# A change to a kernel

A Trainium2 kernel in Tile. Each change is traced through the code before it is run; then its result is given, and at the end why.

## The inputs

From the reference program:

~~~python
D_MODEL = 1024
BATCH = 1
SEQ = 256
DEPTH = 2
N_A_LAYERS = DEPTH // 2
N_B_LAYERS = DEPTH - N_A_LAYERS
HEAD_DIM = 64
RWKV_HEADS = D_MODEL // HEAD_DIM
DECAY_LORA = 64
AAA_LORA = 64
GATE_LORA = 160
ATTN_HEADS = D_MODEL // HEAD_DIM
KV_HEADS = 4
GROUP = ATTN_HEADS // KV_HEADS
WINDOW = 128
BLOCK = 128
D_FF = 2816
CONV_WIDTH = 3
RMS_EPS = 1e-6
GN_EPS = 64e-5
NEG_INF = -1e30
N_MIXERS = 2
CHUNK = 128
GMLP_WIDTH = 2 * D_MODEL
GMLP_GROUPS = 8
GMLP_GROUP_DIM = GMLP_WIDTH // GMLP_GROUPS
FOX_HEAD_DIM = 64
FOX_HEADS = D_MODEL // FOX_HEAD_DIM
FOX_WIDTH = FOX_HEADS * FOX_HEAD_DIM
Q_BLOCK = 128
D_FF_2 = 4 * D_MODEL
N_GMLP = (DEPTH + 1) // 2
N_FOX = DEPTH // 2
LN_EPS = 1e-5
_drawn_inputs = setup_inputs
def setup_inputs(seed=0):
    out = dict(first_inputs(seed))
    for name, value in second_inputs(seed + 1).items():
        if name != "x":
            out[name + "_2"] = value
    return out
def setup_inputs(seed=0):
    import zlib
    import numpy as np
    out = dict(_drawn_inputs(seed))
    spreads = {}
    factors = {'w_decay1': 8.0,
     'w_decay2': 8.0,
     'sinks': 5.565,
     'conv_b': 3.408,
     'gmlp_ln_g_2': 8.0,
     'gmlp_ln_b_2': 8.0,
     'fox_q_g_2': 30.947,
     'fox_k_g_2': 33.54,
     'mix_norm_g_2': 5.824,
     'mlp_norm_g_2': 3.805}
    for name, (base, spread) in spreads.items():
        noise = np.random.default_rng([zlib.crc32(name.encode()), seed]).standard_normal(out[name].shape)
        drawn = base * np.exp(spread * noise) if base else spread * noise
        out[name] = __import__('jax').numpy.asarray(drawn.astype(out[name].dtype))
    for name, factor in factors.items():
        out[name] = (out[name] * factor).astype(out[name].dtype)
    return out
~~~

## The kernel

This version passes the check below. Parts that the changes do not touch are left out, as marked.

~~~python
from contextlib import nullcontext, ExitStack
import numpy as np
import concourse.bass as bass
import concourse.tile as tile
from concourse import mybir
from concourse._compat import with_exitstack
F32 = mybir.dt.float32
F32R = mybir.dt.float32r
AF = mybir.ActivationFunctionType
ALU = mybir.AluOpType
PSUM = bass.MemoryType.PSUM
P = 128
# ... lines 13 to 36 left out
def _order(n_up, per, n_dn, lag, tail, front=True):
# ... lines 38 to 42 left out
    for u in range(n0, n_up):
        seq.append(('U', u))
        while d < n_dn - tail and (u + 1) * per >= 2 * (d + 1) + lag:
            seq.append(('D', d))
# ... lines 47 to 53 left out
def tile_net(ctx: ExitStack, tc: tile.TileContext, x_in, wst, lora1, lora2, cvec, cons, rows, sinks, w_s, foxf, out, dbg=None):
# ... lines 55 to 57 left out
    npool = ctx.enter_context(tc.tile_pool(name='npool', bufs=1))
    ps = ctx.enter_context(tc.tile_pool(name='ps', bufs=4, space=PSUM))
    def psum(name, tag='pp'):
        return ps.tile([P, 512], F32, tag=tag, name=name)
# ... lines 62 to 76 left out
    W = {'mm': [], 'own': {}, 'late': {}, 'fold': {}, 'gate': 0, 'gap': None, 'rawp': None, 'raw': 0, 'cyc': [], 'lim': 0, 'cap': 0, 'dma': 0, 'cv': 0, 'u': 0, 'base': 0}
# ... lines 78 to 88 left out
    def split(upto):
        while W['cv'] < min(upto, W['lim']):
            i = W['cv']
            fetch(i + 1)
            r = raws.pop(i)
            pool, n = W['cyc'][(i - W['base']) % len(W['cyc'])]
            if i in W['own']:
                hl = W['own'].pop(i)(f'hl{i}')
                hi, lo = (hl[:, 0:2048], hl[:, 2048:4096])
            else:
                hi = pool.tile([P, 2048], F32R, tag='hi', name=f'hi{i}', bufs=n)
                lo = pool.tile([P, 2048], F32R, tag='lo', name=f'lo{i}', bufs=n)
            if i in W['late']:
                V.tensor_copy(hi[0:1, 0:2048:SPL], W['late'].pop(i).to_broadcast([1, 2048 // SPL]))
            if W['gate']:
                W['gate'] -= 1
                V.tensor_copy(hi[0:1, 0:2 * SPL:SPL], W['gap'].to_broadcast([1, 2]))
            if i in W['fold']:
                g, w = W['fold'].pop(i)
                for j, q in enumerate(range(0, 2048, w)):
                    A.activation(hi[:, q:q + w], r[:, q:q + w], AF.Copy, scale=g[:, j:j + 1])
                    V.scalar_tensor_tensor(out=lo[:, q:q + w], in0=r[:, q:q + w], scalar=g[:, j:j + 1], in1=hi[:, q:q + w].bitcast(F32), op0=ALU.mult, op1=ALU.subtract)
            else:
                for q in range(0, 2048, SPL):
                    A.copy(hi[:, q:q + SPL], r[:, q:q + SPL])
                    pe_ = G if {57: 12, 58: 12, 59: 12}.get(i, 0) >> q // SPL & 1 else V
                    pe_.tensor_tensor(out=lo[:, q:q + SPL], in0=r[:, q:q + SPL], in1=hi[:, q:q + SPL].bitcast(F32), op=ALU.subtract)
            units[i] = (hi, lo)
            W['cv'] += 1
            fetch(i + 1 + W['raw'])
    def unit(ahead=None):
        i = W['u']
        W['u'] += 1
        split(min(i + (len(W['cyc']) if ahead is None else ahead), W['cap']))
        return units.pop(i)
    def weights(cyc, lim):
        W.update(cyc=cyc, lim=lim, base=W['cv'])
# ... lines 126 to 132 left out
    def mm3(o, lh, ll, rh, rl, start, stop):
        W['mm'].append(PE.matmul(o, lhsT=lh, rhs=rh, start=start, stop=False))
# ... lines 135 to 137 left out
    def rsqrt(pool, out, ss, scale, eps_i, w, nm, bias=None):
# ... lines 139 to 148 left out
    def grow(key, gate=None):
        g = npool.tile([P, D], F32, tag='grow', name=f'g_{key}', bufs=2)
# ... lines 151 to 155 left out
    def ssq_half(src, h, nm, st):
        jk = npool.tile([P, 512], F32, tag='junk', name=f'jk_{nm}{h}', bufs=1)
        ss = npool.tile([P, 1], F32, tag=f'ss{h}', name=f'ss_{nm}{h}', bufs=2)
        A.activation(jk, src, AF.Square, accum_out=ss)
        st[h] = ss
        if h == 0:
            bb = npool.tile([P, 1], F32, tag='bb', name=f'bb_{nm}', bufs=2)
            V.tensor_scalar(out=bb, in0=ss, scalar1=4.0 / D, scalar2=4e-06, op0=ALU.mult, op1=ALU.add)
            st['b'] = bb
    def ssq_fin(st, nm, rs=None):
        if rs is None:
            rs = npool.tile([P, 1], F32, tag='rsq', name=f'rsq_{nm}', bufs=3)
        rsqrt(npool, rs, st[1], 1.0 / D, 0, 1, nm, bias=st['b'])
        return rs
    def rms_of_x(t, nm, rs=None, ms4=None):
# ... lines 171 to 176 left out
    def rms_rows(pool, nm):
# ... lines 178 to 180 left out
        for t in range(2):
            rs, ms4 = (pool.tile([P, 1], F32, name=f'{n_}{t}_{nm}') for n_ in ('rs', 'ms'))
            rms_of_x(t, nm, rs, ms4)
            rss.append(rs)
            mss.append(ms4)
        def rows_go():
            for t in range(2):
                b = npool.tile([P, 512], F32, tag='xn', name=f'rb_{nm}{t}', bufs=3)[:, 0:P]
# ... lines 189 to 193 left out
    def to_T(t, rs, g, nm, hi=None, lo=None, full=None):
        for hf in range(2):
            sl = slice(hf * 512, hf * 512 + 512)
            raw = g is None and rs is None
            xn = xt[t][:, sl] if raw else npool.tile([P, 512], F32, tag='xn', name=f'xn_{nm}{t}{hf}', bufs=3)
            if raw:
                pass
            elif full is not None or g is None:
                V.tensor_scalar_mul(xn, xt[t][:, sl], rs)
            elif rs is None:
                V.tensor_tensor(out=xn, in0=xt[t][:, sl], in1=g[:, sl], op=ALU.mult)
            else:
                V.scalar_tensor_tensor(out=xn, in0=xt[t][:, sl], scalar=rs, in1=g[:, sl], op0=ALU.mult, op1=ALU.mult)
            pt = psum(f'pt_{nm}{t}{hf}')
            for k in range(4):
                PE.transpose(pt[:, k * P:(k + 1) * P], xn[:, k * P:(k + 1) * P], ident)
# ... lines 210 to 220 left out
    def prep(key, norm=True, fold=False):
        o = {}
        def go(t):
            if t == 0:
                o['X'] = xhl(xp, f'X_{key}', bufs=1)
            rs = rms_of_x(t, key) if norm else None
            o[t] = rs
            to_T(t, rs, o['g'], key, *o['X'])
        def front(t):
            if t == 0:
                o['hl'] = [unit(ahead=1) for _ in range(2)]
            tsl = slice(t * P, t * P + P)
            XH, XL = o['X']
            pt = o['pt', t] = psum(f'F_{key}_{t}')
            for u, (hi, lo) in enumerate(o['hl']):
                h3 = hi.rearrange('p (k c) -> p k c', k=4)
                l3 = lo.rearrange('p (k c) -> p k c', k=4)
                for kk in range(4):
                    k = u * 4 + kk
                    mm3(pt, XH[:, k, tsl], XL[:, k, tsl], h3[:, kk, :], l3[:, kk, :], k == 0, k == KD - 1)
        o['key'] = key
        o['load'] = lambda: o.update(g=None if fold else grow(key))
        o['go'] = go
        o['front'] = front
        return o
    def xhl(pool, nm, k=KD, tag='XH', bufs=2):
        hl = pool.tile([P, 2, k, T], F32R, tag=tag, name=f'{nm}_x', bufs=bufs)
        XP[nm] = hl
        return (hl[:, 0], hl[:, 1])
    def modeA_unit(XH, XL, nm, ahead=None):
        hi, lo = unit(ahead)
        h3 = hi.rearrange('p (k c) -> p k c', k=KD)
        l3 = lo.rearrange('p (k c) -> p k c', k=KD)
        pt = psum(nm)
        for f in range(2):
            fs = slice(f * P, f * P + P)
            for k in range(KD):
                mm3(pt[:, f * T:(f + 1) * T], h3[:, k, fs], l3[:, k, fs], XH[:, k, :], XL[:, k, :], k == 0, k == KD - 1)
        return pt
    def unit_parts(X2, nm):
        hi, lo = unit()
        h3 = hi.rearrange('p (k c) -> p k c', k=KD)
        l3 = lo.rearrange('p (k c) -> p k c', k=KD)
        pts = []
        for f in range(2):
            fs = slice(f * P, f * P + P)
            pt = psum(f'{nm}_{f}')
            W['mm'].append(PE.matmul(pt, lhsT=h3[:, 0, fs], rhs=X2[:, :, 0, :], start=True, stop=False))
            for k in range(KD):
                W['mm'].append(PE.matmul(pt[:, 0:T], lhsT=l3[:, k, fs], rhs=X2[:, 0, k, :], start=False, stop=False))
            for k in range(1, KD):
                PE.matmul(pt, lhsT=h3[:, k, fs], rhs=X2[:, :, k, :], start=False, stop=k == KD - 1)
            pts.append(pt)
        return pts
    def whole(out, pt):
        A.copy(out, pt[:, T:2 * T])
        V.tensor_tensor(out=out, in0=pt[:, 0:T], in1=out, op=ALU.add)
    def modeB_wide(XH, XL, nm):
        pts = [psum(f'{nm}_{t}') for t in range(2)]
        for u in range(2):
            hi, lo = unit()
            h3 = hi.rearrange('p (k c) -> p k c', k=4)
            l3 = lo.rearrange('p (k c) -> p k c', k=4)
            for kk in range(4):
                k = u * 4 + kk
                for t in range(2):
                    tsl = slice(t * P, t * P + P)
                    mm3(pts[t], XH[:, k, tsl], XL[:, k, tsl], h3[:, kk, :], l3[:, kk, :], k == 0, k == KD - 1)
        return pts
    def front_A(pool, pre, nm):
        pz = [psum(f'{nm}T{i}') for i in range(2)]
        for t in range(2):
            z = pool.tile([P, 512], F32, tag='zt', name=f'{nm}z{t}', bufs=1)
            A.copy(z, pre['pt', t])
            for i in range(4):
                o_ = i % 2 * T + t * P
# ... lines 297 to 303 stand in the diff
        l4 = lo.rearrange('p (k h c) -> p k h c', k=2, h=2)
        for kk in range(2):
            xh, xl = xs(u, kk, t)
            for h in hs:
                mm3(acc[t][h], xh, xl, h4[:, kk, h, :], l4[:, kk, h, :], u == 0 and kk == 0, u == nu - 1 and kk == 1)
    def pre_sqrt(after):
        q = npool.tile([1, 1], F32, tag='psq', name='psq', bufs=1)
        A.activation(q, after, AF.Sqrt, bias=epst[0:1, 0:1], scale=0.0)
    def down_tail(acc, xs, us, nu, done, nxt):
        hls = [unit(ahead=len(us) + 2 - i) for i in range(len(us))]
        ga = {'kvg': 12, 'mx0': 12, 'ml1': 9, 'ml0': 9, 'mx1': 9, 'n12': 9}.get(nxt['key'] if nxt else '', 99)
# ... lines 315 to 320 stand in the diff
            for h in range(2):
                for hl, u in list(zip(hls, us))[0 if t else -1:]:
                    down_go(acc, xs, hl, u, nu, t, (h,))
                if t * h and nxt is not None:
                    if ga < 99:
                        with tc.high_priority(), tc.issue_after(W['mm'][ga - 13].ins):
                            nxt['go'](0)
                    nxt['front'](0)
                with tc.high_priority():
                    done(t, h, acc[t])
            if nxt is not None and (t or ga >= 99):
                with tc.high_priority():
                    nxt['go'](t)
        if nxt is not None:
            W.update(gate=1, gap=nxt['X'][1][0:1, KD - 1, T - 1:T])
            nxt['front'](1)
    def down(xs, nm, done, tail, nxt, acc=None, u0=0):
        nu = KD // 2
        acc = acc or newacc(nm)
        for u in range(u0, nu - tail):
            hl = unit()
            for t in range(2):
                down_go(acc, xs, hl, u, nu, t)
        down_tail(acc, xs, list(range(nu - tail, nu)), nu, done, nxt)
    def kslices(XH, XL):
        return lambda u, kk, t: (XH[:, 2 * u + kk, t * P:(t + 1) * P], XL[:, 2 * u + kk, t * P:(t + 1) * P])
    def post_norm_res(g, nm):
        st = [{}, {}]
        ag = [[None, None], [None, None]]
        def done(t, h, acc):
            sl = slice(h * 512, (h + 1) * 512)
            ssq_half(acc[h], h, f'p{nm}{t}', st[t])
            a_ = npool.tile([P, 512], F32, tag='xn', name=f'ag_{nm}{t}{h}', bufs=3)
            V.tensor_tensor(out=a_, in0=acc[h], in1=g[:, sl], op=ALU.mult)
            ag[t][h] = a_
            if h == 1:
                rs = ssq_fin(st[t], f'p{nm}{t}')
                for q in range(2):
                    sq = slice(q * 512, (q + 1) * 512)
                    V.scalar_tensor_tensor(out=xt[t][:, sq], in0=ag[t][q], scalar=rs, in1=xt[t][:, sq], op0=ALU.mult, op1=ALU.add)
        return done
    def res(t, h, acc):
        sl = slice(h * 512, (h + 1) * 512)
        V.tensor_tensor(out=xt[t][:, sl], in0=acc[h], in1=xt[t][:, sl], op=ALU.add)
    def dump(i):
        if dbg is not None:
            for t in range(2):
                nc.gpsimd.dma_start(dbg[i, t * P:(t + 1) * P, :], xt[t])
    pinned = [None]
    def pin(*fs):
        for f in fs:
            ins = nc.cur_bb.bb.instructions
            n = len(ins)
            f()
            for i in nc.cur_bb.bb.instructions[n:]:
                if i.engine == mybir.EngineType.PE:
                    if pinned[0] is not None:
                        tc.add_manual_dep(i, pinned[0].name, mybir.DependencyInfo(mybir.DependencyClass.NoSync, mybir.DependencyReason.DATA), reason='pin')
                    pinned[0] = i
    def rwkv(nxt):
        with tc.tile_pool(name='rw', bufs=1) as wp:
            def t2k(nm):
                return wp.tile([P, 512], F32, tag='t2k', name=nm, bufs=5)
            EC = wp.tile([P, KD, 4], F32, name='EC')
            bns = wp.tile([P, 2, H], F32, name='bns')
            oka = wp.tile([P, 32], F32, name='oka')[:, 0:KD]
            HX = wp.tile([P, 4128], F32, tag='H', name='HX')[:, 0:KD * (2 * T + 1)].rearrange('p (k t) -> p k t', k=KD)
            hT, xx = (HX[:, :, 0:T + 1], HX[:, :, T + 1:2 * T + 1])
            V.memset(hT[:, :, 0:1], 0.0)
            g00 = cv[:, CV['n00']:CV['n00'] + 8]
            nc.sync.dma_start(cs[:, 0:P], cons[:, 0:P])
            nc.sync.dma_start(cv, cvec)
            l1 = wp.tile([P, 2, KD, 128], F32, tag='AR', name='l1')
# ... lines 394 to 398 left out
            def wload(upto):
                while len(kw) < upto:
                    u = len(kw)
                    tag = ('hi', 'lo')[u % 2] if u % 6 < 4 else 'raw'
                    kw.append(w0.tile([P, 2048], F32, tag=tag, name=f'kw{u}', bufs=2))
# ... lines 404 to 411 left out
            for t in range(2):
                with tc.high_priority():
                    rs = rms_of_x(t, 'n00')
                    if t == 1:
                        q = npool.tile([1, 1], F32, tag='psq', name='pth', bufs=1)
# ... lines 417 to 428 left out
            def proj(nm, u, X):
                w3 = kw[u].rearrange('p (k c) -> p k c', k=KD)
                pts, mms = ([psum(f'{nm}_{f}')[:, 0:T] for f in range(2)], [])
                for f in range(2):
                    for k in range(KD):
                        mms.append(PE.matmul(pts[f], lhsT=w3[:, k, f * P:(f + 1) * P], rhs=X[:, k, :], start=k == 0, stop=k == KD - 1))
# ... lines 435 to 447 left out
            for k in range(0, KD, 3):
                n = min(3, KD - k)
                g_ = npool.tile([P, 512], F32, tag='xn', name=f'l1g{k}', bufs=3)[:, 0:n * 160].rearrange('p (k c) -> p k c', c=160)
# ... lines 451 to 477 left out
            for m in range(4):
                ls = t2k(f'ls{m}')
# ... lines 480 to 507 left out
            def k_mm(u, f):
                w3 = kw[u].rearrange('p (k c) -> p k c', k=KD)
                pk = psum(f'pk{u}_{f}')[:, 0:T]
                for k in range(KD):
                    PE.matmul(pk, lhsT=w3[:, k, f * P:(f + 1) * P], rhs=XK[:, k, :], start=k == 0, stop=k == KD - 1)
                if f == 0:
                    kst[u] = (t2k(f'kkr{u}'), t2k(f's1_{u}'))
# ... lines 515 to 524 left out
            def k_nrm(u):
# ... lines 526 to 538 left out
                nb = t2k(f'nb{u}')
                A.copy(nb.rearrange('p (h x) -> p h x', h=8), nr.unsqueeze(2).to_broadcast([P, 8, 64]))
                kn.append((kkr, nb))
# ... lines 542 to 549 left out
            def r_mm(u, f):
                w3 = kw[4 + u].rearrange('p (k c) -> p k c', k=KD)
                pt = psum(f'pr{u}_{f}')[:, 0:T]
# ... lines 553 to 564 left out
            XX = []
            def pm_(c, hf):
                tp, pc = (c // 2, c % 2)
                if tp not in Ms:
                    Ms[tp] = wp.tile([P, 2, 16, P], F32, tag='EH'[tp], name=f'M{tp}')
                M = Ms[tp]
# ... lines 571 to 579 left out
                if hf:
                    if not XX:
                        XX.append(wp.tile([P, 2, 32, 32], F32, tag='kt', name='XDL'))
                    for q in (2, 3) if pc == 0 else (0, 1):
                        qs = slice(q * 32, q * 32 + 32)
                        A.copy(XX[0][qs, 0, tp * 16:tp * 16 + 16, :], M[qs, pc, :, qs])
# ... lines 586 to 588 left out
            def v_mm(t, a, b):
                for n in range(a, b):
                    hf, k = (n // KD, n % KD)
                    if k == 0:
                        pvs[t, hf] = psum(f'pv{hf}_{t}')
# ... lines 594 to 597 left out
                pin(Vm(0, 0, 2), B(3), M_(2, 1), M_(3, 1), Vm(0, 2, 3), M_(0, 0), M_(0, 1), Vm(0, 3, 4), M_(1, 0), M_(1, 1), Vm(0, 4, 16))
                V.tensor_copy(bns, pb[:, 0:2 * H].rearrange('p (t h) -> p t h', t=2))
            XDL, = XX
            XD, XI = (XDL[:, 0], XDL[:, 1])
            with tc.high_priority():
                TL = wp.tile([P, 32, 32], F32, tag='av', name='TL')
                V.transpose(out=XI, in_=XD.rearrange('p s t -> p t s'))
                G.memset(TL, 0.0)
                G.memset(TL.rearrange('p i j -> p (i j)')[:, 0::33], 1.0)
                for j in range(31):
                    n = 31 - j
                    tm = wp.tile([P, 256], F32, tag='mix', name=f'tm{j}', bufs=4)
                    tv = tm[:, 0:n * (j + 1)].rearrange('p (i c) -> p i c', c=j + 1)
                    V.tensor_tensor(out=tv, in0=XI[:, j + 1:32, j:j + 1].to_broadcast([P, n, j + 1]), in1=TL[:, j:j + 1, 0:j + 1].to_broadcast([P, n, j + 1]), op=ALU.mult)
                    V.tensor_tensor(out=TL[:, j + 1:32, 0:j + 1], in0=TL[:, j + 1:32, 0:j + 1], in1=tv, op=ALU.add)
                TtD, TnD = (XD, XI)
                V.transpose(out=TnD.rearrange('p s j -> p j s'), in_=TL.rearrange('p i j -> p j i'))
                chain = V.transpose(out=TtD.rearrange('p s i -> p i s'), in_=TL)
            def kT_(c):
                for hf in range(2):
                    pk = psum(f'pkt{c}{hf}', 'acc')
                    ksl = KB[:, hf * 4:hf * 4 + 4, c * P:(c + 1) * P]
                    for jj in range(4):
                        PE.transpose(pk[:, jj * P:(jj + 1) * P], ksl[:, jj, :], ident)
                    A.copy(ksl, pk.rearrange('p (j x) -> p j x', j=4))
            vs_ = XRK.rearrange('p a k t -> p a (k t)')
            vc = vs_[:, 0].rearrange('p (t d) -> p t d', t=2)
            mn_ = wp.tile([P, 2, H], F32, name='mn')
            mns = [mn_[:, t] for t in range(2)]
            nmn = wp.tile([P, 32], F32, name='nmn')[:, 0:H]
            def v_out(t):
                if t == 0:
                    for h in range(H):
                        A.activation(vc[:, 0, h * DH:(h + 1) * DH], pvs[0, h // 8][:, h % 8 * DH:(h % 8 + 1) * DH], AF.Copy, accum_out=mns[0][:, h:h + 1])
                    A.mul(nmn, mns[0], -1.0 / DH)
                    A.mul(mns[0], mns[0], 1.0 / DH)
                    for h in range(H):
                        A.activation(vc[:, 0, h * DH:(h + 1) * DH], vc[:, 0, h * DH:(h + 1) * DH], AF.Identity, bias=nmn[:, h:h + 1])
                else:
                    for hf in range(2):
                        V.tensor_reduce(out=mns[1][:, hf * 8:hf * 8 + 8], in_=pvs[1, hf].rearrange('p (h x) -> p h x', h=8), op=ALU.add, axis=mybir.AxisListType.X)
                    V.tensor_scalar_mul(mns[1], mns[1], 1.0 / DH)
                    for hf in range(2):
                        V.tensor_tensor(out=vc[:, 1, hf * 512:(hf + 1) * 512].rearrange('p (h x) -> p h x', h=8), in0=pvs[1, hf].rearrange('p (h x) -> p h x', h=8), in1=mns[1][:, hf * 8:hf * 8 + 8].unsqueeze(2).to_broadcast([P, 8, 64]), op=ALU.subtract)
            gg = {}
            def g_mm(t):
                pg = psum(f'pg{t}', 'acc')[:, 0:160]
                for k in range(KD):
                    PE.matmul(pg, lhsT=xg[:, k, t * P:(t + 1) * P], rhs=l1g[k], start=k == 0, stop=k == KD - 1)
                if t == 0:
                    gg['s'] = npool.tile([P, D], F32, tag='grow', name='ggs', bufs=2)[:, 0:512].rearrange('p (t c) -> p t c', t=2)
                A.activation(gg['s'][:, t, 0:160], pg, AF.Sigmoid)
                A.copy(gg['s'][:, t, 160:192], gg['s'][:, t, 128:160])
            def g_T():
                pt = psum('pgT', 'acc')
                for t in range(2):
                    PE.transpose(pt[:, t * P:(t + 1) * P], gg['s'][:, t, 0:P], ident)
                    PE.transpose(pt[0:64, T + t * P:T + (t + 1) * P], gg['s'][:, t, P:P + 64], ident)
                gg['T'] = npool.tile([P, D], F32, tag='grow', name='ggT', bufs=2)[:, 0:512]
                A.copy(gg['T'][:, 0:T], pt[:, 0:T])
                A.copy(gg['T'][0:64, T:2 * T], pt[0:64, T:2 * T])
                pre_sqrt(gg['T'][0:1, 0:1])
            gt = wp.tile([P, KD, T], F32, tag='gt', name='gt')
            def gt_mm(i):
                pgs = [psum(f'pgt{i}{b}', 'acc') for b in range(2)]
                for m in range(2):
                    for b in range(2):
                        f = 4 * i + 2 * m + b
                        PE.matmul(pgs[b][:, m * T:(m + 1) * T], lhsT=l2g[:, 0, f * P:(f + 1) * P], rhs=gg['T'][:, 0:T], start=True, stop=False)
                    for b in range(2):
                        f = 4 * i + 2 * m + b
                        qs = slice(b * 32, b * 32 + 32)
                        PE.matmul(pgs[b][:, m * T:(m + 1) * T], lhsT=l2g[qs, 1, f * P:(f + 1) * P], rhs=gg['T'][qs, T:2 * T], start=False, stop=True)
                for b in range(2):
# ... lines 672 to 678 stand in the diff
                    for s0, s1_, pc in qq:
                        PE.matmul(pgm[s1_, s * 32:(s + 1) * 32], lhsT=Ms[tp][s0, pc, s, s1_], rhs=TnD[s0, tp * 16 + s, :], start=True, stop=True)
                for (s0, s1_, pc), cp in zip(qq, (A.copy, V.tensor_copy)):
                    ctx_['gm'] = cp(gms[tp][s1_, :], pgm[s1_, :])
            def tt_base(tp):
                sl = slice(tp * 16, tp * 16 + 16)
                for s0, s1_, pc in qq:
                    G.memset(Tt[s1_, sl, 0], 0.0)
                    G.tensor_copy(Tt[s0, sl, 0], TtD[s0, sl])
                    G.tensor_copy(Tt[s1_, sl, 1], TtD[s1_, sl])
            def wm_mm(tp):
                pwm = psum(f'pwm{tp}', 'acc')
                for s in range(16):
                    for s0, s1_, pc in qq:
                        PE.matmul(pwm[s0, s * 32:(s + 1) * 32], lhsT=gms[tp][s1_, s * 32:(s + 1) * 32], rhs=TtD[s1_, tp * 16 + s, :], start=True, stop=True)
                for (s0, s1_, pc), cp in zip(qq, (A.copy, V.tensor_copy)):
                    ctx_['tt'] = cp(Tt[s0, tp * 16:tp * 16 + 16, 1, :], pwm[s0, :].rearrange('p (s x) -> p s x', s=16))
            K_, Gm, Gt = ((lambda *a, f=f: lambda: f(*a)) for f in (kT_, g_mm, gt_mm))
            with tc.high_priority():
                pin(K_(0), K_(1), K_(2))
                v_out(0)
                pin(Vm(1, 0, 16), Gm(0))
            W.update(dma=12, cv=12, u=12, base=12, cap=12)
            fetch(12 + RAW_B)
            VT = [vc]
            SBt = vs_[:, 1].rearrange('p (a b j e x) -> p a b j e x', a=2, b=2, j=4, e=2)
            with tc.issue_after(chain.ins):
                G.memset(SBt, 0.0)
            RHs = wp.tile([P, 2, 2, 8, 64], F32, tag='RH', name='RHs')
            for pc in range(2):
                G.memset(RHs[(0, 64)[pc]:(64, 128)[pc], pc], 0.0)
            SE, yts = ([None, None], {})
            ctx_, yk = {}, {}
            def geo(c):
                r0, a0 = (0, 64) if c % 2 == 0 else (64, 0)
                return (c // 2, c % 2, slice(c * P, (c + 1) * P), r0, a0, slice(r0, r0 + 64), slice(a0, a0 + 64))
            def vsl(hf):
                return slice(hf * 512, hf * 512 + 512)
            def yview(c, hf, rs_):
                return yts[c // 2, hf][rs_].rearrange('p (j e x) -> p e j x', j=4, e=2)
            def c_pre(c, hf):
                t, pc, csl, r0, a0, rs_, as_ = geo(c)
                if pc == 0:
                    yts[t, hf] = npool.tile([P, 512], F32, tag='junk' if t * hf else 'xn', name=f'yt{t}{hf}', bufs=1 if t * hf else 3)
                UV, RH = (t2k(f'UV{c}{hf}').rearrange('p (s x) -> p s x', s=8), RHs[:, pc, hf])
                G.memset(UV[as_], 0.0)
                if 1:
                    A.copy(UV[rs_].rearrange('p (e j) x -> p e j x', e=2), vc[rs_, t, vsl(hf)].rearrange('p (j e x) -> p e j x', j=4, e=2))
                ctx_[c, hf] = (UV, RH)
            def c_k(c, hf, s):
                t, pc, csl, r0, a0, rs_, as_ = geo(c)
                if s == 0:
                    yk[c, hf] = psum(f'yk{c}{hf}')
                PE.matmul(yk[c, hf][as_, s * 64:(s + 1) * 64], lhsT=Ms[t][:, pc, hf * 8 + s, a0:a0 + 64], rhs=ctx_[c, hf][0][:, s, :], start=s == 0, stop=c == 0 and s == 7)
            def rh(c, hf):
                t, pc, csl, r0, a0, rs_, as_ = geo(c)
                ctx_['r', hf] = (A.copy, V.tensor_copy)[hf](ctx_[c, hf][1][as_], yk[c, hf][as_].rearrange('p (s x) -> p s x', s=8))
            def c_a(c, hf):
                t, pc, csl, r0, a0, rs_, as_ = geo(c)
                Sp = SBt[:, hf, (c + 1) % 2]
                y4 = yk[c, hf].rearrange('p (e j x) -> p e j x', e=2, j=4)
                for jj in range(4):
                    for o_, p_ in ((a0, as_), (r0, rs_)):
                        PE.matmul(y4[p_, :, jj, :], lhsT=AR[:, hf * 4 + jj, c * P + o_:c * P + o_ + 64], rhs=Sp[:, jj, :, :], start=o_ == r0 and jj == 0, stop=o_ == a0 and jj == 3)
                rh(c, hf)
            def c_b(c, hf):
                t, pc, csl, r0, a0, rs_, as_ = geo(c)
                UV, RH = ctx_[c, hf]
                pu = psum(f'pu{c}{hf}', 'acc')
                for s in range(8):
                    PE.matmul(pu[as_, s * 64:(s + 1) * 64], lhsT=Tt[:, t * 16 + hf * 8 + s, :, :].rearrange('p c x -> p (c x)'), rhs=RH[:, s, :], start=True, stop=True)
                    if 0 < c < 3:
                        c_k(c + 1, hf, s)
                ctx_['u', hf] = ctx_['u', c, hf] = (V.tensor_copy, A.copy)[hf](UV[as_], pu[as_, :].rearrange('p (s x) -> p s x', s=8))
            def c_s(c, hf):
                UV, RH = ctx_[c, hf]
                Sn = SBt[:, hf, c % 2]
                psn = psum(f'psn{c}{hf}', 'acc')
                for jj in range(4):
                    for e in range(2):
                        es_ = slice(e * 64, e * 64 + 64)
                        PE.matmul(psn[es_, jj * 64:(jj + 1) * 64], lhsT=KB[:, hf * 4 + jj, c * P + e * 64:c * P + e * 64 + 64], rhs=UV[:, e * 4 + jj, :], start=True, stop=True)
                for e in range(2):
                    es_ = slice(e * 64, e * 64 + 64)
                    p3 = psn[es_, 0:256].rearrange('p (j x) -> p j x', j=4)
                    if c > 0:
                        ctx_['s'] = V.tensor_tensor(out=Sn[es_, :, e, :], in0=p3, in1=SE[hf][es_], op=ALU.add)
                    else:
                        ctx_['s'] = V.tensor_copy(Sn[es_, :, e, :], p3)
                if c < 2:
                    se = wp.tile([P, 4, 64], F32, tag='mix', name=f'SE{c}{hf}', bufs=4)
                    for e in range(2):
                        es_ = slice(e * 64, e * 64 + 64)
                        ecb = EC[es_, hf * 4:hf * 4 + 4, c + 1:c + 2].to_broadcast([64, 4, 64])
                        ctx_['e', c] = G.tensor_tensor(out=se[es_], in0=Sn[es_, :, e, :], in1=ecb, op=ALU.mult)
                    SE[hf] = se
            def c_y(c, hf):
                t, pc, csl, r0, a0, rs_, as_ = geo(c)
                UV, RH = ctx_.pop((c, hf))
                for s in range(8):
                    PE.matmul(yk[c, hf][rs_, s * 64:(s + 1) * 64], lhsT=Ms[t][:, pc, hf * 8 + s, r0:r0 + 64], rhs=UV[:, s, :], start=c == 0 and s == 0, stop=s == 7)
                ctx_['y', c, hf] = (V.tensor_copy if c == 3 and hf else A.copy)(yview(c, hf, rs_), yk.pop((c, hf))[rs_].rearrange('p (e j x) -> p e j x', e=2, j=4))
            Y = []
            def bonus(t, ps=(None, None)):
                mb = wp.tile([P, 32], F32, tag='mb', name=f'mb{t}', bufs=1)[:, 0:H]
                G.tensor_tensor(out=mb, in0=mns[t], in1=bns[:, t], op=ALU.mult)
                for p_, an in enumerate(ps):
                  with tc.issue_after(an.ins) if an else nullcontext():
                   for h in range(8 * p_, 8 * p_ + 8):
                    hs_ = vc[:, t, h * DH:(h + 1) * DH]
                    ctx_['b'] = A.activation(hs_, hs_, AF.Identity, bias=mb[:, h:h + 1], scale=bns[:, t, h:h + 1])
            def gn(t):
                vr = wp.tile([P, H], F32, tag='vr', name=f'vr{t}', bufs=2)
                for hf in range(2):
                    sq = t2k(f'gsq{t}{hf}')
                    ctx_['sq'] = A.activation(sq, yts[t, hf], AF.Square)
                    V.tensor_reduce(out=vr[:, hf * 8:hf * 8 + 8], in_=sq.rearrange('p (h x) -> p h x', h=8), op=ALU.add, axis=mybir.AxisListType.X)
                rs = wp.tile([P, H], F32, tag='grs', name=f'grs{t}', bufs=2)
                rsqrt(wp, rs, vr, 1.0 / DH, 1, H, f'gn{t}')
                for hf in range(2):
                    y3 = yts[t, hf].rearrange('p (h x) -> p h x', h=8)
                    V.tensor_tensor(out=y3, in0=y3, in1=rs[:, hf * 8:hf * 8 + 8].unsqueeze(2).to_broadcast([P, 8, 64]), op=ALU.mult)
            def gnT(t, hf):
                pts = [psum(f'{n_}{t}{hf}', 'acc') for n_ in ('pbv', 'pyt')]
                for pt, in_ in zip(pts, (vc[:, t, vsl(hf)], yts[t, hf])):
                    for k in range(4):
                        PE.transpose(pt[:, k * P:(k + 1) * P], in_[:, k * P:(k + 1) * P], ident)
                ks, tsl = (slice(hf * 4, hf * 4 + 4), slice(t * P, t * P + P))
                ya = t2k(f'ya{t}{hf}')
                for k in range(4):
                    A.activation(ya[:, k * P:(k + 1) * P], pts[1][:, k * P:(k + 1) * P], AF.Identity, bias=cvc('gn_b', hf * 4 + k), scale=cvc('gn_g', hf * 4 + k))
                V.tensor_tensor(out=ya, in0=pts[0], in1=ya, op=ALU.add)
                p4 = ya.rearrange('p (k t) -> p k t', k=4)
                V.tensor_tensor(out=p4, in0=p4, in1=gt[:, ks, tsl], op=ALU.mult)
                if not Y:
                    yy = wp.tile([P, 32 * 129], F32R, tag='E', name='yT')[:, 0:4096].rearrange('p (a k t) -> p a k t', a=2, k=KD)
                    Y.extend((yy[:, 0], yy[:, 1]))
                YH, YL = Y
                A.copy(YH[:, ks, tsl], p4)
                V.tensor_tensor(out=YL[:, ks, tsl], in0=p4, in1=YH[:, ks, tsl].bitcast(F32), op=ALU.subtract)
            def two(f, c):
                return lambda: [f(c, hf) for hf in range(2)]
            def k8(c):
                return lambda: [c_k(c, hf, s) for hf in range(2) for s in range(8)]
            def two(f, c):
# ... lines 824 to 835 stand in the diff
                    v_out(1)
                two(c_pre, 2)()
                pin(k8(1), two(c_a, 1))
                r1 = (ctx_['r', 0], ctx_['r', 1])
                pin(Gm(1), two(c_b, 1), g_T, two(c_s, 1), two(c_y, 1))
# ... lines 841 to 847 stand in the diff
            with tc.issue_after(s1.ins):
                gn(0)
            with tc.high_priority():
                pin(two(c_s, 2), two(c_y, 2), two(c_a, 3))
# ... lines 852 to 864 stand in the diff
                with tc.issue_after(W['mm'][-5].ins):
                    for hf in range(2):
                        gnT(1, hf)
            W['mid'] = mid
            g1 = grow('n01')
            nxt['load']()
            down(kslices(*Y), 'wo', post_norm_res(g1, 'n01'), 4, nxt)
        dump(0)
    def updown(fp, order, nd, nm, up, done, nxt, fr=None):
        acc = newacc(nm)
        hs = {}
        def htile(d):
            if d not in hs:
                hs[d] = (fp.tile([P, 2, T], F32R, tag='HHh', name=f'{nm}h{d}', bufs=TAIL + 3), fp.tile([P, 2, T], F32R, tag='HHl', name=f'{nm}l{d}', bufs=TAIL + 3))
            return hs[d]
        for n, pt in enumerate(fr()) if fr else ():
            up(n, htile, pt)
        if nxt is not None:
            nxt['load']()
        def xs(u, kk, t):
            tsl = slice(t * P, t * P + P)
            return (hs[u][0][:, kk, tsl], hs[u][1][:, kk, tsl])
        for w, n in order:
            if w == 'U':
                up(n, htile)
            elif w == 'F':
                continue
            elif n < nd - TAIL:
                hl = unit()
                for t in range(2):
                    down_go(acc, xs, hl, n, nd, t)
        us = list(range(nd - TAIL, nd))
        if nxt is not None:
            pre_sqrt(hs[nd - 1][0][0:1, 1, T - 1:T].bitcast(F32))
            W['late'].update(((W['u'] + TAIL + i, hs[nd - 1][1][0:1, 1, T - 1:T]) for i in (1,)))
        down_tail(acc, xs, us, nd, done, nxt)
    def ffn(l, pre, nxt):
        with tc.tile_pool(name=f'ff{l}', bufs=1) as fp:
            X2 = XP['X_' + pre['key']]
            cb = CV[f'conv{l}']
            g3 = grow(f'n{l}3')
            def cw(i, f):
                return cv[:, cb + i * 44 + f:cb + i * 44 + f + 1]
            def up(f, htile, pt=None):
                pts = unit_parts(X2, f'pu{l}_{f}') if pt is None else None
                ab = fp.tile([P, 2, T], F32, tag='ab', name=f'ab{l}_{f}', bufs=3)
                for s in range(2):
                    fi = s * NF + f
                    if pts:
                        z = fp.tile([P, T], F32, tag='zs', name=f'zs{l}_{f}{s}', bufs=2)
                        whole(z, pts[s])
                    else:
                        z = pt[:, s * T:(s + 1) * T]
                    A.activation(ab[:, s, :], z, AF.Identity, bias=cw(3, fi), scale=cw(2, fi))
                    V.scalar_tensor_tensor(out=ab[:, s, 1:T], in0=z[:, 0:T - 1], scalar=cw(1, fi), in1=ab[:, s, 1:T], op0=ALU.mult, op1=ALU.add)
                    V.scalar_tensor_tensor(out=ab[:, s, 2:T], in0=z[:, 0:T - 2], scalar=cw(0, fi), in1=ab[:, s, 2:T], op0=ALU.mult, op1=ALU.add)
                ge = fp.tile([P, T], F32, tag='ge', name=f'ge{l}_{f}', bufs=2)
                A.activation(ge, ab[:, 0, :], AF.Gelu_apprx_tanh)
                hx = fp.tile([P, T], F32, tag='hx', name=f'hx{l}_{f}', bufs=2)
                V.tensor_tensor(out=hx, in0=ge, in1=ab[:, 1, :], op=ALU.mult)
                hh, hl = htile(f // 2)
                split_act(hh[:, f % 2, :], hl[:, f % 2, :], hx)
            updown(fp, ORD_FFN, NF // 2, f'fd{l}', up, post_norm_res(g3, f'n{l}3'), nxt, lambda: front_A(fp, pre, f'ff{l}'))
        dump(1 + 2 * l)
    def mlp(i, pre, nxt):
        with tc.tile_pool(name=f'ml{i}', bufs=1) as fp:
            X2 = XP['X_' + pre['key']]
            r2 = []
            for t in range(2):
                rs = rms_of_x(t, f'ml{i}')
                q = fp.tile([P, 32], F32, name=f'r2_{i}{t}')[:, 0:1]
                V.tensor_tensor(out=q, in0=rs, in1=rs, op=ALU.mult)
                r2.append(q)
            def up(u, htile, pt=None):
                r = fp.tile([P, 512], F32, tag='r', name=f'r{i}_{u}', bufs=2)
                hx = fp.tile([P, 512], F32, tag='hx', name=f'mh{i}_{u}', bufs=2)
                if pt is None:
                    for f, p1 in enumerate(unit_parts(X2, f'pm{i}_{u}')):
# ... lines 943 to 956 left out
    def attend(ap, qT, kT, vv, oview, kidx, vidx, Lof, bias, sink, gate, nm, rsq=None):
# ... lines 958 to 1006 left out
        def pv(n, hg, tag='acc'):
# ... lines 1008 to 1011 left out
            for i0 in range(0, 8, per):
# ... lines 1013 to 1017 left out
                PT = ap.tile([P, 512], F32, tag='t2k', name=f'PT{nm}{n}{hg}{i0}', bufs=3)
# ... lines 1019 to 1029 left out
            else:
                o = ap.tile([P, 4, P], F32, tag='t2k', name=f'og{nm}{n}{hg}', bufs=3)
# ... lines 1032 to 1034 left out
    def swa(pre, nxt):
        with tc.tile_pool(name='swa', bufs=1) as ap:
# ... lines 1037 to 1039 left out
            RW = 1
# ... lines 1041 to 1050 left out
            def kv(t, pt):
# ... lines 1052 to 1056 left out
                kd = ap.tile([P, 4, 2, DH], F32, tag='t2k', name=f'kd{t}', bufs=3)
# ... lines 1058 to 1084 left out
            for tk in 'q0 k0 k1 q1 s10 q2 s00 q3 s11 p10 p00 s01 D p11 p01'.replace('/', ' ').split():
# ... lines 1086 to 1089 left out
                elif tk == 'W':
                    split(W['u'] + 4)
# ... lines 1092 to 1106 left out
    def gmlp(pre, nxt):
        with tc.tile_pool(name='gm', bufs=1) as gp:
# ... lines 1109 to 1116 left out
            RW = 1
            rss, _, rows_ = rms_rows(gp, 'gm') if RW else (None, None, None)
# ... lines 1119 to 1173 left out
    def fox(pre, nxt):
        with tc.tile_pool(name='fx', bufs=1) as ap, ExitStack() as es:
            XH, XL = pre['X']
            RW = 0
# ... lines 1178 to 1197 left out
            def t2k(nm):
                return ap.tile([P, 512], F32, tag='t2k', name=nm, bufs=3)
            def qk(which, hf):
                pv = modeB_wide(XH, XL, f'fqk{which}{hf}') if which + hf else [pre['pt', t] for t in range(2)]
                qns = []
                for t in range(2):
                    sq = t2k(f'fsq{which}{hf}{t}')
# ... lines 1205 to 1210 left out
                    qns.append(sq)
# ... lines 1212 to 1229 left out
            def forget():
                pf = psum('pf', 'acc')
                for k in range(KD):
                    xf = npool.tile([P, 512], F32, tag='xn', name=f'xf{k}', bufs=3)[:, 0:T]
                    V.tensor_tensor(out=xf, in0=XH[:, k, :].bitcast(F32), in1=XL[:, k, :].bitcast(F32), op=ALU.add)
                    PE.matmul(pf[0:H, 0:T], lhsT=wf[:, k, :], rhs=xf, start=k == 0, stop=k == KD - 1)
                fl, fa = (npool.tile([P, 512], F32, tag='xn', name=n_, bufs=3) for n_ in ('fl', 'fa'))
# ... lines 1237 to 1305 left out
            for tk in 's00 a0 s01 b0 g1 s10 p00 s11 g2 g3 p10 p01 p11'.replace('/', ' ').split():
# ... lines 1307 to 1316 left out
    w0 = ctx.enter_context(tc.tile_pool(name='wp0', bufs=1))
    W.update(rawp=w0, raw=RAW_B)
    W.update(cyc=[(w0, 2)] * 2, lim=18)
# ... lines 1320 to 1373 left out
    slot = np.arange(16).reshape(2, 4, 2).transpose(0, 2, 1).reshape(16)
# ... lines 1375 to 1408 left out
~~~

## The check

Each version is built for the chip and then run in the instruction-level simulator with its race detector on. The run must end, and the outputs must be finite and agree with the reference within bounds. A version can fail by a data race, a semaphore race, a deadlock, NaN or inf, wrong values, a read of memory that it has not written, or a refusal by the build. The simulator fills memory that was never written with NaN and refuses most reads of bytes that still belong to an earlier tile. Tile gives a tile its slot at its first write; tiles of one tag take their slots in the order in which the code first writes them, while other ready work may be reordered; a deadlock over slots is found when the kernel is built.

## Change 1, to the kernel above

~~~diff
--- before.py
+++ after.py
@@ -297,7 +297,7 @@
                 PE.transpose(pz[i // 2][:, o_:o_ + P], z[:, i * P:(i + 1) * P], ident)
         return pz
     def newacc(nm):
-        return [[psum(f'{nm}_{t}{h}', 'acc') for h in range(2)] for t in range(2)]
+        return [[psum(f'{nm}_{t}{h}', 'acc') for h in range(2)] for t in range(1 if 'mid' in W else 2)]
     def down_go(acc, xs, hl, u, nu, t, hs=(0, 1)):
         hi, lo = hl
         h4 = hi.rearrange('p (k h c) -> p k h c', k=2, h=2)
@@ -315,6 +315,7 @@
         for t in range(2):
             if t and 'mid' in W:
                 W.pop('mid')()
+                acc.append([psum(f'dt_{h}', 'acc') for h in range(2)])
             if t == 0:
                 for hl, u in zip(hls[:-1], us):
                     down_go(acc, xs, hl, u, nu, t)
@@ -672,7 +673,7 @@
                     A.copy(gt[:, 4 * i + b:4 * i + 4:2, :], pgs[b].rearrange('p (m t) -> p m t', m=2))
             Tt = wp.tile([P, 32, 2, 32], F32, tag='av', name='Tt')
             qq = [(slice(q0 * 32, q0 * 32 + 32), slice(q1 * 32, q1 * 32 + 32), pc) for q0, q1, pc in ((0, 1, 1), (2, 3, 0))]
-            gms = [t2k(f'gm{tp}') for tp in range(2)]
+            gms = [npool.tile([P, 512], F32, tag='xn', name='gm0', bufs=3), npool.tile([P, 512], F32, tag='junk', name='gm1', bufs=1)]
             def gm_mm(tp):
                 pgm = psum(f'pgm{tp}', 'acc')
                 for s in range(16):
@@ -824,12 +825,13 @@
                 return lambda: [f(c, hf) for hf in range(2)]
             with tc.high_priority():
                 two(c_pre, 0)()
+                two(c_pre, 1)()
+                bonus(0)
                 pin(lambda: gm_mm(0), k8(0))
                 with tc.issue_after(ctx_['gm'].ins):
                     two(rh, 0)()
                 tt_base(0)
                 pin(lambda: wm_mm(0), lambda: gm_mm(1), two(c_b, 0), lambda: wm_mm(1))
-                two(c_pre, 1)()
                 tt_base(1)
                 pin(two(c_s, 0), two(c_y, 0))
                 with tc.issue_after(ctx_['s'].ins):
@@ -841,7 +843,6 @@
                 s1 = ctx_['s']
                 two(c_pre, 3)()
                 pin(two(c_a, 2), Gt(0), two(c_b, 2))
-            bonus(0, (ctx_['u', 1, 1], ctx_['u', 2, 1]))
             W.update(cap=NU)
             with tc.issue_after(r1[0].ins), tc.issue_after(r1[1].ins):
                 split(13)
@@ -852,13 +853,16 @@
             pin(lambda: gnT(0, 0))
             with tc.high_priority():
                 pin(two(c_b, 3), Gt(1))
+            with tc.issue_after(ctx_['u', 0].ins), tc.issue_after(ctx_['u', 1].ins):
+                split(14)
             pin(lambda: gnT(0, 1))
             with tc.high_priority():
                 pin(two(c_y, 3))
             with tc.issue_after(ctx_['y', 3, 0].ins), tc.issue_after(ctx_['y', 3, 1].ins):
+                gn(1)
+            with tc.issue_after(ctx_['y', 3, 0].ins), tc.issue_after(ctx_['y', 3, 1].ins):
                 for i, tag in ((14, 'KB'), (15, 'AR')):
                     W['own'][i] = lambda nm, tag=tag: wp.tile([P, 4096], F32R, tag=tag, name=nm)
-                gn(1)
                 split(16)
             bonus(1, (ctx_['u', 2, 1], ctx_['sq']))
             def mid():
~~~

### Trace

1. Hunks in order.
 - `newacc`: returns one `acc` pair instead of two when `'mid' in W`.
 - `down_tail`: after `W.pop('mid')()`, appends the second pair (PSUM tag `acc`).
 - `gms`: two `t2k` tiles become `gm0` in npool tag `xn` (bufs=3) and `gm1` in npool tag `junk` (bufs=1).
 - Main sequence: `c_pre` for c=1 and `bonus(0)` move before `gm_mm(0)`; the old `bonus(0, ...)` with its two ordering edges goes.
 - Tail: `split(14)` is added after `c_b(3)`, and `gn(1)` gets its own block before the `own` entries.

2. Is `acc[1]` ever used before it exists? `down` is called with tail 4 and nu = KD // 2 = 4, so `range(0, 0)` makes no trip. `W['mid'] = mid` precedes `down`, so `newacc` gives one row. In `down_tail`, t=0 touches `acc[0]` only; at t=1 the pop runs, then the append, then `down_go(..., 1, ...)`. Later `updown` calls find no `mid` and get two rows. Slots are given at first write, so the later `psum` call does not move any bank. Closed by the position of `acc.append`.

3. Does the early `bonus(0)` spoil a reader of `vc`? It rewrites `vc[:, 0, ...]` in place as v*bns + mb. The UV copies from t=0 belong to c=0 and c=1 (`c // 2`), and both `c_pre` calls now stand above it. c=2,3 read `vc[rs_, 1, ...]`. The remaining reader of t=0 is `gnT`, which wants the bonus value. `mns[0]` was scaled in `v_out(0)` and `bns` was copied above. With `ps=(None, None)`, `nullcontext()` is entered for both halves, covering heads 0 to 15. The values hold.

4. Do the UV tiles fit `t2k` with 5 slots? UV00, UV01, UV10, UV11 take four and UV20 the fifth; UV21 needs UV00, released by `c_y(0)`, which is written before `c_pre` of c=2. UV30 and UV31 follow `c_y(1)`. No loop here; moving `gms` off the tag even eases it.

5. Does `split(14)` reach an `own` unit? It handles i=13 only, after `split(13)` handled 12. Both use the two-deep `hi`/`lo` pair; units 14 and 15 get their `own` entries before `split(16)`. Clean. `gn(1)` comes before them with the same edges.

6. What does tag `junk` hold for `gm1`? `yt11` is the next printed `junk` tile, first written by `c_y(2)`, well after `wm_mm(1)` reads `gm1`. No conflict is seen there.

7. Who owns tag `xn` when `gm0` is first written? The loop `for k in range(0, KD, 3)` makes k=0, 3, 6: tiles `l1g0`, `l1g3`, `l1g6`, holding 3, 3 and 2 slices of 160 columns. That is three tiles in a tag of bufs=3. `g_mm` reads `rhs=l1g[k]` for k=0..7, eight slices, matching 3+3+2. The lines that put the slices into `l1g` are left out; the name and counts indicate that they are views of these tiles.

8. When are those tiles released? `g_mm(t)` reads all eight slices for each t. t=0 is `pin(Vm(1, 0, 16), Gm(0))`; t=1 is `pin(Gm(1), two(c_b, 1), ...)`. So each of the three slots stays occupied until matmuls of `Gm(1)`.

9. Before the change, the next `xn` tiles were `yt00` and `yt01`, first written by the copies of `c_y(0)`. Those copies could wait for `Gm(1)`: the PE work between is `k8(1)` and `c_a(1)`, needing UV and SBt, not yt. yk10 and yk11 can take the `pp` banks freed by `v_out(1)`, beside yk00 and yk01. So that wait is satisfiable.

10. Now `gm0` precedes them. Its writes are the copies in `gm_mm(0)`, `cp(gms[tp][s1_, :], pgm[s1_, :])`, which need an `xn` slot and hence `Gm(1)`. `wm_mm(0)` takes `lhsT=gms[tp][...]` and needs those copies. `pin` adds a manual dependency from each PE instruction to the previous pinned one, so `Gm(1)` stands behind `wm_mm(0)`, `gm_mm(1)`, `c_b(0)` and more. The cycle is: gm0 copy, slot of `l1g0`, `Gm(1)`, pin chain, `wm_mm(0)`, gm0 copy. Also `two(rh, 0)` is issued after `ctx_['gm']`, so it stalls too. High priority cannot break a missing slot.

11. Weighing: the other hunks close. The slot cycle holds on every schedule, since the pin fixes PE order and three live `l1g` tiles fill the tag. The remaining doubt is the unprinted filling of `l1g`. The forecast is a deadlock over slots, found when the kernel is built.

Verdict before the run: it deadlocks (chance of passing: 12 in 100).

### Result

The version deadlocked.

~~~text
DeadlockException: Deadlock detected!
Tile UV21_1314 (needed by I-1315, InstMemset from kernel.py::725) is waiting for a slot of tag 't2k' of pool 'rw' (bufs=5); all of that tag's slots are held by UV00_1035, UV01_1039, UV10_1042, UV11_1045, UV20_1310.
Tile raw14_1542 (needed by I-1543, InstDMACopy from kernel.py::86) is waiting for a slot of tag 'raw' of pool 'wp0' (bufs=2); all of that tag's slots are held by raw12_1026, raw13_1028.
Tile gm0_924 (needed by I-1099, InstTensorCopy from kernel.py::683) is waiting for a slot of tag 'xn' of pool 'npool' (bufs=3); all of that tag's slots are held by l1g0_219, l1g3_221, l1g6_223.
If the tiles on a line above must be live at the same time, raise bufs= for their tag or give some of them another tag.
  line 1410, in kernel: build(nc, arrays)
  line 1403, in build: with tile.TileContext(nc) as tc:
~~~

## Trying a fix

Step 10 found this fault, with the holders counted in steps 7 and 8: `gm0_924` at line 683 waits on `xn`, held by `l1g0_219`, `l1g3_221`, `l1g6_223`. The `UV21_1314` and `raw14_1542` lines likely follow. Only `gm0` needs another tag; `t2k` has a fifth slot.

~~~diff
--- before.py
+++ after.py
@@ -674,5 +674,5 @@
             Tt = wp.tile([P, 32, 2, 32], F32, tag='av', name='Tt')
             qq = [(slice(q0 * 32, q0 * 32 + 32), slice(q1 * 32, q1 * 32 + 32), pc) for q0, q1, pc in ((0, 1, 1), (2, 3, 0))]
-            gms = [npool.tile([P, 512], F32, tag='xn', name='gm0', bufs=3), npool.tile([P, 512], F32, tag='junk', name='gm1', bufs=1)]
+            gms = [t2k('gm0'), npool.tile([P, 512], F32, tag='junk', name='gm1', bufs=1)]
             def gm_mm(tp):
                 pgm = psum(f'pgm{tp}', 'acc')
~~~

`UV00`, `UV01`, `UV10`, `UV11` and `gm0` fill the five `t2k` slots. `wm_mm(0)` frees `gm0` for `UV20` without waiting for `Gm(1)`, and `c_y(0)` frees two more before `UV21` is needed. `UV20` no longer has a free slot at once, but nothing before `wm_mm(0)` reads it. The remaining risk is an unprinted holder of `junk` when `gm1` is written, or a fault in the later hunks. The count favours a pass. Chance of passing: 82 in 100.

The patched version passed the check.

The run confirms that moving `gm0` alone ends the deadlock. It passes with `gm1` in `junk` and the early `c_pre(1)` and `bonus(0)` kept; the patched version was not run on a chip. The patch cures the fault for the check. It gives up `gm0`'s move off `t2k`, so `UV20` needs a slot released first. The run does not test any kept hunk alone.

## Why change 1 failed

A tile can get its slot only if the last uses of the slot's holder do not depend on that tile's own first write. The rule comes from slots given at first write; here the PE order that `pin` adds closes the cycle for all three `xn` slots. Before the change `gms` used `t2k`, so the `gm_mm(0)` copies did not wait for the `l1g` tiles. The next printed `xn` tiles, `yt00` and `yt01`, could wait because `Gm(1)` does not need them.

On a chip. The build stops while the instructions are being ordered, so no program exists and nothing reaches a chip.

The trace in hindsight. The forecast of a deadlock was right. Step 10 decided it, with the tile counts of steps 7 and 8. One aside in step 10 is only half true: "`two(rh, 0)` is issued after `ctx_['gm']`, so it stalls too". `issue_after` binds only instructions on that instruction's engine. `ctx_['gm']` ends as the `V.tensor_copy`, so only the hf=1 `rh` gets the edge; the hf=0 one is `A.copy`. The ring does not need it. Step 7 rested on the left-out filling of `l1g`; the message settles which tiles hold the slots. The patched version keeps `gm1` in `junk`, which agrees with step 6.

To carry over. When a tile is moved to another tag, list the tiles that hold that tag's slots at its first write and find their last uses; if every holder has a last use that depends on the moved tile's first write, through data, slots or an added order, no slot ever frees.
